# A change to a kernel

A Trainium2 kernel in raw Bass. Each change is traced through the code before it is run; then its result is given, and at the end why.

## The inputs

From the reference program:

~~~python
D_MODEL = 1024
BATCH = 1
SEQ = 256
DEPTH = 2
GRID_W = 64
CTX_LEN = 256
D_MIX = D_MODEL
HEAD_DIM = 64
ATT_W = D_MIX // 2
N_HEADS = ATT_W // HEAD_DIM
N_KV_HEADS = 2
GQA_GROUP = N_HEADS // N_KV_HEADS
KV_W = N_KV_HEADS * HEAD_DIM
CONV_W = D_MIX // 4
FOUR_W = D_MIX - ATT_W - CONV_W
FOUR_HEADS = 4
FOUR_HEAD_DIM = FOUR_W // FOUR_HEADS
CONV_K = 31
WINDOW = 128
BLOCK = 128
ROPE_BASE = 10000.0
EPS = 1e-6
NEG_INF = -1e30
SPLITS = (ATT_W, KV_W, KV_W, ATT_W, CONV_W, CONV_W, CONV_W, FOUR_W, FOUR_W)
IN_W = ATT_W + 2 * KV_W + ATT_W + 3 * CONV_W + 2 * FOUR_W
DEPTH_2 = 1
ROPE_THETA = 10000.0
RMS_EPS = 1e-6
Q_BLOCK = 128
A_HEADS = 8
A_KV_HEADS = 2
IDX_HEADS = 4
IDX_DIM = 64
TOPK_MAX = 256
B_PATTERNS = ((128, 1), (512, 4), (2048, 16))
B_N_GROUPS = 3
B_HEADS = 8
MEM_LEN = 256
M_HEADS = 4
M_HEAD_DIM = 128
BRANCH_WIDTH = 512
N_BRANCHES = 3
MOE_GROUPS = 4
EXPERTS_PER_GROUP = 4
N_EXPERTS = 16
MOE_TOPK = 2
EXPERT_HIDDEN = 512
IN_WIDTH = 6212
def setup_inputs(seed=0):
    out = dict(first_inputs(seed))
    for name, value in second_inputs(seed + 1).items():
        if name != "x":
            out[name + "_2"] = value
    return out
def setup_inputs(seed=0):
    import zlib
    import numpy as np
    out = dict(_drawn_inputs(seed))
    spreads = {}
    factors = {'attn_sink': 8.0,
     'conv_b': 3.333,
     'conv_ln_g': 4.75,
     'conv_ln_b': 3.989,
     'b_four': 4.503,
     'g_mem_2': 8.0,
     'b_gate_2': 2.725,
     'b_group_2': 29.84,
     'b_sub_2': 43.792,
     'g_final_2': 7.774,
     'g_ffn_2': 6.942}
    for name, (base, spread) in spreads.items():
        noise = np.random.default_rng([zlib.crc32(name.encode()), seed]).standard_normal(out[name].shape)
        drawn = base * np.exp(spread * noise) if base else spread * noise
        out[name] = jnp.asarray(drawn.astype(out[name].dtype))
    for name, factor in factors.items():
        out[name] = (out[name] * factor).astype(out[name].dtype)
    return out
~~~

## The kernel

This version passes the check below. Parts that the changes do not touch are left out, as marked.

~~~python
from contextlib import ExitStack
import numpy as np
import concourse.bass as bass
from concourse import mybir
ALU = mybir.AluOpType
ACT = mybir.ActivationFunctionType
AX = mybir.AxisListType
F32 = mybir.dt.float32
P = 128
D = 1024
KT = D // P
SEQ = 256
TT = SEQ // P
DEPTH = 2
# ... lines 15 to 22 left out
CB, CA, KK, VV, QQ, FU, GA, GC, GF = 0, 2, 4, 5, 6, 10, 12, 16, 18
# ... lines 24 to 32 left out
FIRST1 = [CB, CB + 1, CA, CA + 1, *ROPED1, GF, VV, FU, FU + 1, GF + 1]
TILES1 = [t for t in FIRST1 if t not in (VV, FU, FU + 1)]
GATES = IN1 - len(FIRST1)
FIRST_PAIRED = (4 + FIRST1.index(KK)) // 2
# ... lines 37 to 39 left out
LAG = {"l0": 2, "l1": 2, "abm": 2}
HELD = 6
# ... lines 42 to 72 stand in the diff
G_PART, G_READ, G_ADDED = V_PART + 7 * 3, V_READ + 5 * 3, V_ADDED + 3 * 3
G_WEIGHTS, G_TOKENS = V_WEIGHTS + 4 * 3, V_TOKENS + 4
# ... lines 75 to 77 left out
MIX_ORDER = (6, 7, 4, 5, 0, 1, 2, 3)
FIRST_IN2 = (4 + 14 + 4 * 8 + 6 + 2 * (KT + 2) + IN1) // 2
# ... lines 80 to 85 stand in the diff
UNIT = 2
SLOTS = 6
BASE = PADDED // UNIT
# ... lines 89 to 124 left out
N_C1 = _n
# ... lines 126 to 177 left out
def build(nc, w_stream, ada_in, x_in, mem_in, cols_in, wfour_in, wsmall_in, c0_in, c1_in, c2_in, slots_in, mv_kept, mem_kept, slots, rows, out):
    ctx = ExitStack()
    with ctx:
        def sb(name, shape):
            return ctx.enter_context(nc.sbuf_tensor(name, shape, F32))
        def sem(name):
            return ctx.enter_context(nc.semaphore(name))
        ring = sb("ring", [P, SLOTS, UNIT, KT * P])
        X = sb("X", [P, 2, KT, SEQ])
        H = sb("H", [P, 2, KT, SEQ])
        PR = sb("PR", [P, 2 * IN1, SEQ])
        UN = sb("UN", [P, 4352])
        Y = sb("Y", [P, 16, SEQ])
        NB = sb("NB", [P, 2048])
# ... lines 192 to 205 left out
        CW = sb("CW", [P, 4096])
# ... lines 207 to 228 left out
        P1 = PR.rearrange("p (t s) n -> p t s n", s=2)
# ... lines 230 to 247 left out
        E1 = PR.rearrange("p t n -> p (t n)")
        TK = E1[:, 0:2048].rearrange("p (t n) -> p t n", t=TT)
        TE = E1[:, 2048:3072].rearrange("p (k n) -> p k n", k=KT)
        SG = E1[:, 3072:3584]
        HT = c0[:, C0["ones_d"][0]:C0["tri"][1]].rearrange("p (k n) -> p k n", k=4)
        YS = E1[:, 4608:5632]
        SEL = E1[:, 5632:5888].rearrange("p (t n) -> p t n", t=TT)
        PX = E1[:, 5888:5888 + TT * EC].rearrange("p (t n) -> p t n", t=TT)
        MK1 = E1[:, 6032:6064].rearrange("p (t n) -> p t n", t=TT)
        CN = E1[:, 6064:6072]
        SW = X1[:, 0:256].rearrange("p (t n) -> p t n", t=TT)
        SWT = X1[:, 256:512]
        XT = H[:, 0, :, :].rearrange("p k n -> p (k n)").rearrange("p (t n) -> p t n", t=TT)
        YG = [Y.rearrange("p t n -> p (t n)")[:, q * D:(q + 1) * D] for q in range(4)]
        XG = YG[2].rearrange("p (t n) -> p t n", t=TT)
# ... lines 263 to 274 stand in the diff
        spare = [P1[:, t:t + 2, 1, :] for t in (0, 2, QQ, QQ + 2, FU, GA, GA + 2, GA + 4)]
        spare += [X1[:, QUARTER * q:QUARTER * (q + 1)].rearrange("p (a n) -> p a n", a=2) for q in range(4)]
        S_OUT += [spare[3 * n:3 * n + 3] for n in range(4)]
        V_T = [SP[:, 3072 * g:3072 * (g + 1)].rearrange("p (q k n) -> p q k n", q=3, k=4) for g in range(2)]
        V_T = [[x[:, q, :, :] for q in range(3)] for x in V_T]
        V_T.append([x.rearrange("p (k n) -> p k n", k=4) for x in (MORE[:, 0:1024], MORE[:, 1024:2048], X1[:, 1024:2048])])
        V_S = H[:, 1, :, :].rearrange("p k n -> p (k n)").rearrange("p (q k n) -> p q k n", q=4, k=4)
        G_S = [MORE[:, 512 * q:512 * (q + 1)] for q in range(4)] + [X1[:, 1024:1536], X1[:, 1536:2048]]
        G_S = [G_S[0:3], G_S[3:6]]
        M_S = [[E1[:, 512 * (3 * x + q):512 * (3 * x + q + 1)] for q in range(3)] for x in range(2)]
        G_T = NB.rearrange("p (q k n) -> p q k n", q=4, k=4)
# ... lines 286 to 303 left out
        sc = ctx.enter_context(nc.psum_tensor("sc", [P, 2, 1024], F32))
# ... lines 305 to 314 left out
        ada_landed = [sem(f"ada_landed{b}") for b in range(ADA_BLOCKS)]
# ... lines 316 to 334 left out
        lin_ready, lin_taken = sem("lin_ready"), sem("lin_taken")
# ... lines 336 to 338 left out
        fill_ready, fill_taken, gates_act, gated = (sem(n) for n in ("fill_ready", "fill_taken", "gates_act", "gated"))
# ... lines 340 to 343 left out
        roped, conv_done, conv_sq, conv_norm, conv_act, four_even, four_odd = (
            sem(n) for n in ("roped", "conv_done", "conv_sq", "conv_norm", "conv_act", "four_even", "four_odd"))
        weights_mixed, tokens_mixed, half_in = (sem(n) for n in ("weights_mixed", "tokens_mixed", "half_in"))
        quarter_made, quarter_read, quarter_added = (sem(n) for n in ("quarter_made", "quarter_read", "quarter_added"))
# ... lines 348 to 352 left out
        shifted = {n: sem(f"shifted_{n}") for n in ("l0", "l1")}
        four_ready, four_taken = sem("four_ready"), sem("four_taken")
# ... lines 355 to 375 left out
        def t1(name):
            return cb[:, slice(*C1[name])]
        def t2(name):
# ... lines 379 to 384 stand in the diff
        def out_half(x, p, s):
            return x[:, :, 0, s * P:(s + 1) * P] if p >= 4 else x[:, :, s, :]
# ... lines 387 to 391 left out
        def v_banks(g):
            return sc[:, g % 2, 0:SEQ], sc[:, g % 2, 512:512 + SEQ], aux[g % 2][:, 0:SEQ]
        def b_banks(c, x):
            a, b = 512 * (c % 2), 512 * ((c + 1) % 2)
            return sc[:, x, a:a + P], aux[x][:, 0:P], sc[:, x, b:b + P]
        def b_at(c, x, product):
            return B_PART + 14 * c + {1: 1, 2: 3, 6: 5, 5: 7, 7: 9, 3: 11, 4: 13}[product] + x
# ... lines 399 to 427 left out
        def item(q, ks, mask, vs, bank, scale, sink=None, to=None, qs=None):
# ... lines 429 to 483 left out
        turn = {}
        T_LAST = {}
        V_TURN = {}
        block = ctx.enter_context(nc.Block())
        @block.tensor
        def _(pe):
# ... lines 490 to 534 left out
            def unit_of_pair():
                u = at["block"] // UNIT
                at["block"] += UNIT
                at["owed"], at["open"] = at["owed"] + at["open"], 0
                pe.wait_ge(unit_in[u % SLOTS], 16 * (u // SLOTS + 1))
                return ring[:, u % SLOTS, :, :]
            def quarter(dst, left, right, start=True):
                for i in range(4):
                    part = left[:, i * P:(i + 1) * P] if len(left.shape) == 2 else left[:, i // 2, i % 2 * P:i % 2 * P + P]
                    m = mm(dst, part, right[:, i, :], start=start and i == 0, stop=i == 3, skip_group_check=True)
                    if i < 3:
                        frees(m)
                return m
            def paired_in(n):
                w, (s1, s2, s4) = unit_of_pair(), S_IN[n]
                lo, hi = LO_HI
                t1, t3, t2, t4 = T_IN
                alpha, beta, gamma = in_banks(n)
                if n < 2:
                    pe.wait_ge(open_taken, n + 1)
                    pe.wait_ge(aux_taken, at["aux"])
                    pe.wait_ge(fill_taken, ADA_BLOCKS)
                else:
                    pe.wait_ge(quarter_read, 5 * (n - 1))
                    pe.wait_ge(quarter_added, 3 * (n - 1))
                quarter(alpha, w[:, 0, lo], H[:, 0, 0:4, :]).then_inc(quarter_made, 1)
                quarter(beta, w[:, 0, hi], H[:, 0, 4:8, :]).then_inc(quarter_made, 1)
# ... lines 562 to 564 left out
                quarter(alpha, s2, t2, start=False).then_inc(quarter_made, 1)
                quarter(gamma, s1, t1).then_inc(quarter_made, 1)
                pe.wait_ge(quarter_read, 5 * n + 2)
                quarter(alpha, w[:, 1, lo], t3, start=False).then_inc(quarter_made, 1)
                pe.wait_ge(quarter_read, 5 * n + 3)
                pe.wait_ge(weights_mixed, 4 * n + 4)
                quarter(gamma, s4, H[:, 1, 4:8, :], start=False).then_inc(quarter_made, 1)
                pe.wait_ge(quarter_read, 5 * n + 4)
                pe.wait_ge(tokens_mixed, 4)
                quarter(alpha, w[:, 1, hi], t4, start=False).then_inc(quarter_made, 1)
                at["owed"] += 1
            def paired_out(first_p):
                couple = (first_p, first_p + 1)
                hi, lo = LO_HI
                layer = first_p // 4
                t1, t3, t2, t4 = T_OUT[layer]
                first, second = (out_half(YB, first_p, a) for a in range(2))
                w = {}
                for p in couple:
                    assert at["block"] // UNIT == FIRST_OUT[layer] + p % 4
                    w[p] = unit_of_pair()
                    if p % 4 >= 2:
                        pe.wait_ge(quarter_read, OUT_READ + out_at(p - 2, 4))
# ... lines 588 to 593 stand in the diff
                pe.wait_ge(gated, KT * layer + 4)
                for p in couple:
                    for i in (0, 1):
                        m = mm(out_banks(p)[0], w[p][:, 0, lo][:, i * P:(i + 1) * P], first[:, 4 + i, :], start=False, stop=i == 1,
                               skip_group_check=True)
                        if i == 0:
# ... lines 600 to 639 stand in the diff
                        if k0 == 0:
                            filling["w"] = block_of_weights()
                        for k in range(k0, k0 + PER_STEP[layer]):
                            m = mm(bank[:, 0:ns * SEQ], filling["w"][:, k, :], H[:, 0:ns, k, :],
# ... lines 644 to 646 left out
                    if k0 + PER_STEP[layer] == KT:
                        m.then_inc(fill_ready, 1)
                if layer == 0 and i in ADA_TURNS:
                    c = ADA_TURNS[i]
                    pe.wait_ge(fill_taken, ADA_BLOCKS + FILLS[0].index(("ada", c)) + 1)
                    ada_turned(c, SQ[:, c - 1, :])
            def mean_squares(*names):
# ... lines 654 to 656 left out
                for x, bank in enumerate(banks):
                    mm(bank[:, 0:SEQ], t0("ones_d"), SA[:, x * SEQ:(x + 1) * SEQ], start=True, stop=True).then_inc(lin_ready, 1)
# ... lines 659 to 688 left out
            def token_tiles(key, tiles, after_all=None):
                w = [unit_of_weights() for _ in range(2)]
                for n, (src, tt, width) in enumerate(tiles):
                    bank = lin_bank((*key, n))
                    last = after_all is None and n == len(tiles) - 1
# ... lines 694 to 700 left out
                    m.then_inc(lin_ready, 1)
# ... lines 702 to 893 left out
            def paired_values(g):
                lo, hi = (unit_of_weights() for _ in range(2))
                s1, s3, s2, s4 = (V_S[:, q, :, :] for q in range(4))
                t1, t2, t4 = V_T[g]
# ... lines 898 to 920 left out
            def paired_queries(c):
                lo, hi = LO_HI
                s1, s3, s2, s4 = (V_S[:, q, :, :] for q in range(4))
# ... lines 924 to 993 left out
            def paired_gates(c):
                lo, hi = LO_HI
                h11, h12 = H[:, 0, 0:4, 0:P], H[:, 0, 0:4, P:SEQ]
                h21, h22 = H[:, 0, 4:8, 0:P], H[:, 0, 4:8, P:SEQ]
                t1, t3, t2, t4 = (G_T[:, q, :, :] for q in range(4))
# ... lines 999 to 1067 left out
            def paired_merged():
                lo, hi = LO_HI
                h11, h12, h21, h22 = (H[:, 1, k:k + 4, a:a + P] for k in (0, 4) for a in (0, P))
                t1, t3, t2, t4 = (G_T[:, q, :, :] for q in range(4))
# ... lines 1072 to 1140 left out
            one, before = t0("tri")[:, P:2 * P], t0("tri")[:, 0:P]
# ... lines 1142 to 1323 left out
        def _(act):
# ... lines 1325 to 1332 left out
            def half_turned(bank):
                n = ropes[0]
                ropes[0] += 1
                if n >= 2:
                    act.wait_ge(roped, n - 1)
# ... lines 1338 to 1367 left out
            def attention(name, between):
# ... lines 1369 to 1371 left out
                for p in range(n_pairs + lag + 1):
                    between(2 * p)
                    for x in range(2):
# ... lines 1375 to 1382 left out
                        if p < n_pairs:
                            it, g = items[2 * p + x], first[name] + 2 * p + x
                            act.wait_ge(bias_ready, g + 1)
                            lo = 1
                            if it["sink"] is not None:
                                sinks += 1
                                act.wait_ge(sink_in, sinks)
                                lo = 0
                            n, buf = S_of(g)
                            e = buf[:, lo:1 + it["w"]]
# ... lines 1393 to 1395 left out
            def drain(n):
                return {2 * n + 1: MIX_ORDER[0:2], 2 * n + 3: MIX_ORDER[2:4], 2 * n + 5: MIX_ORDER[4:]}
# ... lines 1398 to 1403 stand in the diff
                    if what == "ada":
                        fn(SQ[:, x - 1, :], bank, ACT.Copy).then_inc(fill_taken, 1)
                    else:
                        ns = 2 - layer
                        fn(P1[:, GA + x, 0:ns, :], bank[:, 0:ns * SEQ], ACT.Copy).then_inc(fill_taken, 1)
# ... lines 1409 to 1416 left out
            fn(RV[:, 0, :], sc[:, 0, 0:TT], ACT.Sqrt, bias=col("eps")).then_inc(first_root, 1)
            fn(RT[:, 0, :], sc[:, 0, 256:512], ACT.Sqrt, bias=col("eps")).then_inc(mem_root, 1)
# ... lines 1419 to 1421 left out
            fn(RS[:, :], sc[:, 1, 0:512], ACT.Sqrt, bias=col("eps")).then_inc(first_root, 1)
            def ada_block(b):
                act.wait_ge(fill_ready, b + 1)
                fn(S1[:, b, 1:513], sc[:, b % 2, 512:1024], ACT.Copy).then_inc(fill_taken, 1)
# ... lines 1426 to 1429 left out
            for b in range(ADA_BLOCKS):
                act.wait_ge(mod_ready, b + 1)
                for k in (2 * b, 2 * b + 1):
                    act.wait_ge(normed["l0"], 2 * k + 2)
                    fn(H[:, 1, k, :], H[:, 1, k, :], ACT.Identity, bias=MOD[:, 0, k, 1:2], scale=GS[:, k, 1:2]).then_inc(shifted["l0"], 1)
# ... lines 1435 to 1444 left out
            def memory_again():
                act.dma_start(H[:, 1, :, :].rearrange("p k n -> p (k n)"), mem_kept).then_inc(keys_in, 16)
            def copied_keys(layer):
                for x in range(2):
                    act.wait_ge(keys_ready, 2 * layer + x + 1)
                    fn(PR[:, AT[MK + 2 * layer + x], :], sc[:, x, 0:SEQ], ACT.Copy).then_inc(keys_taken, 1)
            def paired_in(n):
# ... lines 1452 to 1454 left out
                fn(P1[:, t, 0, :], alpha, ACT.Copy).then_inc(quarter_read, 1)
                if n:
                    act.wait_ge(quarter_read, 5 * n)
                    half_turned(P1[:, PAIRED[n - 1][1], 0, :]).then_inc(half_in, 1)
                act.wait_ge(quarter_made, 7 * n + 3)
                fn(P1[:, t, 1, :], alpha, ACT.Copy).then_inc(quarter_read, 1)
                act.wait_ge(quarter_made, 7 * n + 4)
                if n >= 2:
                    act.wait_ge(quarter_added, 3 * (n - 2) + 2)
                fn(SA[:, n % 2 * SEQ:(n % 2 + 1) * SEQ], gamma, ACT.Copy).then_inc(quarter_read, 1)
                act.wait_ge(quarter_made, 7 * n + 5)
                fn(P1[:, u, 1, :], alpha, ACT.Copy).then_inc(quarter_read, 1)
                act.wait_ge(quarter_added, 3 * n + 1)
                half_turned(P1[:, t, 0, :]).then_inc(half_in, 1)
                act.wait_ge(quarter_made, 7 * n + 7)
                fn(P1[:, u, 0, :], alpha, ACT.Copy).then_inc(quarter_read, 1)
            for layer in range(DEPTH):
# ... lines 1472 to 1480 left out
                if layer == 1:
                    copied_keys(0)
                    for t in (CB, CB + 1):
                        take()
                        act.wait_ge(lin_taken, turn[L, t] + 1)
                        fn(P1[:, t, 0, :], P1[:, t, 0, :], ACT.Sigmoid).then_inc(glu_gates, 1)
                for t in TILES1[2:] if layer == 1 else TILES1:
# ... lines 1488 to 1505 left out
                    if layer == 0 and t == GF:
                        for l in range(DEPTH):
                            act.wait_ge(four_ready, l + 1)
                            fn(WF[:, l, 0, :, :].rearrange("p f n -> p (f n)"), sc[:, l, 512:1024], ACT.Copy).then_inc(four_taken, 1)
                            fn(WF[:, l, 1, :, :].rearrange("p f n -> p (f n)"), take()[:, :], ACT.Copy).then_inc(lin_taken, 1)
                    if layer == 0 and t in (CA, CA + 1):
                        act.wait_ge(open_ready, t - CA + 1)
                        fn(P1[:, t, 0:2, :], sc[:, t - CA, 0:512], ACT.Copy).then_inc(open_taken, 1)
# ... lines 1514 to 1519 left out
                    ins = fn(P1[:, t, 0:n, :], bank, ACT.Sigmoid if t < CA else ACT.Copy)
# ... lines 1521 to 1529 left out
                gate_steps = drain(len(STAGES[L]) // 2)
                def between(i):
# ... lines 1532 to 1542 stand in the diff
                                v_ = CV[:, t, 0:ns, :]
                                fn(v_, v_, ACT.Silu, bias=col(f"ln_b{layer}", t), scale=col(f"ln_g{layer}", t)).then_inc(conv_act, 1)
                        g = P1[:, GA + k, 0:ns, :]
# ... lines 1546 to 1551 left out
            for k in range(KT):
# ... lines 1553 to 1555 left out
                elif k == 0:
# ... lines 1557 to 1565 left out
            for t in range(IN2):
                if t == AV:
                    fn(SQ[:, 0, 0:SEQ], take()[:, 0:SEQ], ACT.Copy).then_inc(lin_taken, 1)
                elif BV <= t < BV + 12:
                    if t % 4 == 0:
# ... lines 1571 to 1578 left out
                        if g >= 2:
                            act.wait_ge(quarter_added, V_ADDED + 3 * (g - 2) + 2)
# ... lines 1581 to 1585 left out
                elif t in COUPLES:
# ... lines 1587 to 1590 left out
                    act.wait_ge(lin_taken, turn["in2", t - 1] + 1)
# ... lines 1592 to 1596 left out
                    for x in range(2):
                        act.wait_ge(quarter_made, b_at(c, x, 5))
                        if c:
                            act.wait_ge(quarter_added, b_added(c - 1, x, 5))
# ... lines 1601 to 1607 left out
                    for x in range(2):
                        act.wait_ge(quarter_added, b_added(c, x, 3))
# ... lines 1610 to 1735 left out
        def _(pool):
# ... lines 1737 to 1739 left out
            def mixed(n, u, lo, hi, to):
                w = ring[:, u % SLOTS, :, :]
                pool.wait_ge(unit_in[u % SLOTS], 16 * (u // SLOTS + 1))
                w11, w12, w21, w22 = w[:, 0, lo], w[:, 0, hi], w[:, 1, lo], w[:, 1, hi]
                if len(to[0].shape) == 3:
                    w11, w12, w21, w22 = (x.rearrange("p (a n) -> p a n", a=2) for x in (w11, w12, w21, w22))
                nc.gpsimd.tensor_tensor(to[0], w21, w22, ALU.add).then_inc(weights_mixed, 1)
                pool.wait_ge(weights_mixed, 4 * n + 1)
                nc.gpsimd.tensor_tensor(w21, w11, w21, ALU.subtract).then_inc(weights_mixed, 1)
                nc.gpsimd.tensor_tensor(to[1], to[0], w11, ALU.subtract).then_inc(weights_mixed, 1)
                pool.wait_ge(weights_mixed, 4 * n + 3)
                nc.gpsimd.tensor_tensor(to[2], w12, to[1], ALU.subtract).then_inc(weights_mixed, 1)
            for n in range(len(PAIRED)):
                pool.wait_ge(fill_ready, 3 if n == 0 else 4)
                if n == 0:
                    pool.wait_ge(normed["l0"], 4 * 3)
                    pool.wait_ge(shifted_x, 2 * 3)
# ... lines 1757 to 1776 stand in the diff
            pool.wait_ge(tokens_in, 16)
            pool.wait_ge(rows_in, 1)
# ... lines 1779 to 1799 left out
        def _(dve):
            v = nc.vector
            at = {"aux": 0, "step": 0, "sq": 0}
            def step(ins):
                at["step"] += 1
                ins.then_inc(dve_step, 1)
                return at["step"]
            def after(n):
                dve.wait_ge(dve_step, n)
# ... lines 1809 to 1826 left out
            def norm_both(layer):
                L = f"l{layer}"
                for streams in NORM_ORDER[layer]:
                    dve.wait_ge(lin_taken, turn[f"norm{streams[-1]}"] + 1)
# ... lines 1831 to 1881 left out
            def attention(name, between=lambda i: None):
# ... lines 1883 to 1895 left out
                def read(p):
                    for i in (2 * p, 2 * p + 1):
                        it, s, g = items[i], scored_first[name] + i, first[name] + i
                        if i >= HELD or g >= HELD and name != "abm":
                            dve.wait_ge(lin_ready, T_LAST[g - HELD] + 1)
# ... lines 1901 to 1923 left out
            for layer in range(DEPTH):
# ... lines 1925 to 1927 left out
                if layer == 0:
# ... lines 1929 to 1938 left out
                    for b in range(ADA_BLOCKS):
                        after(n_inverse)
                        for k in (2 * b, 2 * b + 1):
                            for s in range(2):
                                v.tensor_tensor(H[:, s, k, :], X[:, s, k, :], RI[:, s * SEQ:(s + 1) * SEQ], ALU.mult).then_inc(normed[L], 1)
                        modulation_of(b)
                        dve.wait_ge(normed[L], 4 * (b + 1))
                        for k in (2 * b, 2 * b + 1):
                            v.tensor_scalar(H[:, 0, k, :], H[:, 0, k, :], GS[:, k, 0:1], MOD[:, 0, k, 0:1],
                                            ALU.mult, ALU.add).then_inc(shifted_x, 1)
                        if b == 0:
                            dve.wait_ge(mem_root, 1)
                            inverted = step(v.reciprocal(RT[:, 1, :], RT[:, 0, :]))
                            dve.wait_ge(lin_ready, TT)
                            after(inverted)
                            for k in range(KT):
                                v.tensor_tensor(MG[:, k, :], MG[:, k, :], RT[:, 1, :], ALU.mult).then_inc(mem_normed, 1)
                    dve.wait_ge(shifted["l0"], KT)
                    dve.wait_ge(shifted_x, KT)
                    v.tensor_tensor(T_IN[0], H[:, 1, 0:4, :], H[:, 0, 0:4, :], ALU.subtract).then_inc(tokens_mixed, 1)
# ... lines 1959 to 1966 stand in the diff
                if layer == 0:
                    dve.wait_ge(open_taken, 2)
                else:
                    for t in (CB, CB + 1):
                        dve.wait_ge(lin_ready, turn[L, t] + 1)
                        v.tensor_copy(P1[:, t, 0, :], lin[turn[L, t] % 2][:, 0:SEQ]).then_inc(lin_taken, 1)
                    dve.wait_ge(glu_gates, 2)
                    dve.wait_ge(lin_taken, turn[L, CA + 1] + 1)
                dve.wait_ge(pads_ready, 1)
# ... lines 1976 to 1981 stand in the diff
                        k, t = taps.pop(0)
                        after(last[t])
# ... lines 1984 to 1989 left out
                        if taps:
                            last[t] = step(ins)
# ... lines 1992 to 1996 left out
                if layer == 0:
                    for q, (t, u) in enumerate(PAIRED):
# ... lines 1999 to 2004 left out
                        v.tensor_tensor(P1[:, t, 0, :], P1[:, t, 0, :], beta, ALU.add).then_inc(quarter_added, 1)
# ... lines 2006 to 2009 left out
                        v.tensor_tensor(P1[:, u, 1, :], P1[:, u, 1, :], SA[:, q % 2 * SEQ:(q % 2 + 1) * SEQ], ALU.add).then_inc(quarter_added, 1)
                        dve.wait_ge(quarter_made, 7 * q + 6)
                        v.tensor_tensor(P1[:, t, 1, :], P1[:, t, 1, :], gamma, ALU.add).then_inc(quarter_added, 1)
# ... lines 2013 to 2036 left out
                def conv_normed():
                    dve.wait_ge(lin_taken, turn[L, "var"] + 1)
                    after(step(v.reciprocal(RI[:, 0:n], RS[:, 0:n])))
# ... lines 2040 to 2046 stand in the diff
                        modulation(ADA_TURNS[2 * p - 1])
                    n_pairs = len(STAGES[L]) // 2
# ... lines 2049 to 2054 left out
                def gate_by(n_gate):
                    k = MIX_ORDER[n_gate]
                    dve.wait_ge(gates_act, KT * layer + n_gate + 1)
                    if k in (4, 5):
# ... lines 2059 to 2069 stand in the diff
                dve.wait_ge(tokens_mixed, tokens + 1)
                v.tensor_tensor(t2_, second_tokens[:, 0:4, :], t1_, ALU.subtract).then_inc(tokens_mixed, 1)
                v.tensor_tensor(t3_, second_tokens[:, 0:4, :], second_tokens[:, 4:8, :], ALU.subtract).then_inc(tokens_mixed, 1)
                dve.wait_ge(tokens_mixed, tokens + 2)
                v.tensor_tensor(t4_, first_tokens[:, 0:4, :], t2_, ALU.subtract).then_inc(tokens_mixed, 1)
                def joined(p, product, bank, s, t, before=None):
                    dve.wait_ge(quarter_made, OUT_PART + out_at(p, product))
                    if before:
                        dve.wait_ge(quarter_read, OUT_READ + out_at(p, before))
# ... lines 2079 to 2105 left out
                dve.wait_ge(quarter_read, OUT_READ + out_at(base + 3, 4))
            dve.wait_ge(aux_taken, at["aux"])
            for name, c, dst, gain in (("mix", slice(0, SEQ), H[:, 0], GG[:, 2, :]),
                                       ("fin1", slice(SEQ, 512), X[:, 0], col("final_g", 0, KT))):
                dve.wait_ge(lin_taken, turn[name] + 1)
# ... lines 2111 to 2115 left out
            def mixed_queries(c, x):
# ... lines 2117 to 2119 left out
                v.tensor_tensor(t1, w[:, 1, lo], w[:, 0, lo], ALU.subtract).then_inc(weights_mixed, 1)
                v.tensor_tensor(w[:, 1, lo], w[:, 1, hi], w[:, 1, lo], ALU.subtract).then_inc(weights_mixed, 1)
                dve.wait_ge(weights_mixed, n + 1)
                v.tensor_tensor(t2, w[:, 1, hi], t1, ALU.subtract).then_inc(weights_mixed, 1)
                dve.wait_ge(weights_mixed, n + 3)
                v.tensor_tensor(t4, w[:, 0, hi], t2, ALU.subtract).then_inc(weights_mixed, 1)
            for t in range(IN2):
# ... lines 2127 to 2162 left out
                    v.tensor_copy(AVT[:, :, :], take(("turn", ("in2", AV)))[:, 0:SEQ].rearrange("p (t n) -> p t n", t=TT)).then_inc(aux_taken, 1)
                if t == IQ:
                    def mixed_values(g):
                        lo, hi = (ring[:, u % SLOTS, :, :].rearrange("p b (k n) -> p (b k) n", n=512) for u in (FIRST_V + 2 * g, FIRST_V + 2 * g + 1))
                        for u in (FIRST_V + 2 * g, FIRST_V + 2 * g + 1):
                            dve.wait_ge(unit_in[u % SLOTS], 16 * (u // SLOTS + 1))
                        t1, t2, t4 = V_T[g]
# ... lines 2170 to 2177 left out
                    s1, s3, s2, s4 = (V_S[:, q, :, :] for q in range(4))
# ... lines 2179 to 2419 left out
            link(v.tensor_tensor(RF["both"], RF["first"], RF["second"], ALU.add))
            v.tensor_tensor(by_group(MK1), by_group(RF["both"]), over_group(RF["group"]), ALU.mult).then_inc(places_from, 1)
# ... lines 2422 to 2438 left out
            link(v.tensor_reduce(RF["sum"], RF["e"][:, :, 0:4], AX.X, ALU.add))
            link(v.scalar_tensor_tensor(out=RF["sum"], in0=e2, scalar=1.0, in1=RF["sum"], op0=ALU.add, op1=ALU.mult))
# ... lines 2441 to 2444 left out
            link(v.tensor_tensor(RF["both"], RF["weight1"], RF["weight2"], ALU.add))
            link(v.tensor_tensor(by_group(CM), by_group(RF["both"]), over_group(RF["group"]), ALU.mult))
# ... lines 2447 to 2490 left out
            def added(half):
# ... lines 2492 to 2555 left out
def kernel(**inputs):
# ... lines 2557 to 2568 left out
    nothing = np.full(HD - len(iw), a["w_in_2"].shape[2])
    in2 = np.concatenate([aq[grouped], ak, iq, ik, iw, nothing, bq, bk, mq[:3 * P], av, bv, mq[3 * P:]])
    def units(*blocks):
        b = np.concatenate(blocks)
        return b.reshape(len(b) // UNIT, UNIT, P, KT * P).transpose(0, 2, 1, 3).reshape(-1, P, UNIT * KT * P)
    order1 = FIRST1 + list(range(GA, GF))
    tok1 = np.concatenate([in1[P * t:P * t + P] for t in (VV, FU, FU + 1, GF + 1)])
    n = len(FIRST1)
    w_in_0, w_in_1 = (tiles_of(a["w_in"][l][:, in1], IN1)[order1] for l in range(DEPTH))
    for l, w in ((0, w_in_0), (1, w_in_1)):
# ... lines 2579 to 2583 left out
    w_mem[4:] = wide_of(a["w_mem_kv_2"][0][:, 512:])
    ada = [ada_of(a["w_ada"], c) for c in range(1, ADA_CHUNKS)]
# ... lines 2586 to 2592 stand in the diff
    gates = tiles_of(a["w_gate_2"][0], ADA)
    branches = [pairs_of(a["w_branch_2"][0, b][grouped] if b == 0 else a["w_branch_2"][0, b]) for b in range(3)]
# ... lines 2595 to 2605 left out
    w_stream = np.concatenate(head + [units(*stream), *tail]).reshape(N_UNITS, P, UNIT, KT * P)
# ... lines 2607 to 2650 left out
~~~

## The check

Each version is built for the chip and then run in the instruction-level simulator with its race detector on. The run must end, and the outputs must be finite and agree with the reference within bounds. A version can fail by a data race, a semaphore race, a deadlock, NaN or inf, wrong values, a read of memory that it has not written, or a refusal by the build. The simulator fills memory that was never written with NaN and refuses most reads of bytes that still belong to an earlier tile.

## Change 1, to the kernel above

~~~diff
--- before.py
+++ after.py
@@ -42,31 +42,30 @@
 TURNED = 6
 ADA_BLOCKS = 4
 ADA_CHUNKS = DEPTH * 6 // ADA_BLOCKS
-FILLS = ([("gate", 0), ("gate", 1), ("ada", 1), ("gate", 2), ("gate", 3), ("ada", 2), ("gate", 4), ("gate", 5)],
-         [("gate", t) for t in range(GATES)])
-SEQUENCE = (("gate", 0, 0, 4), ("ada", 1, 0, 2), ("gate", 1, 0, 4), ("ada", 1, 2, 2), ("gate", 2, 0, 4), ("ada", 2, 0, 2),
-            ("gate", 3, 0, 4), ("ada", 2, 2, 2), ("gate", 4, 0, 4), ("gate", 5, 0, 4))
+FILLS = ([("ada", 1), ("ada", 2)], [("gate", t) for t in range(GATES)])
+GATE_PAIRS = GATES // 2
+SEQUENCE = (("ada", 1, 0, 2), ("gate", 0, 0, 7), ("ada", 1, 2, 2), ("gate", 1, 0, 7), ("ada", 2, 0, 4), ("gate", 2, 0, 7))
 GATES_FROM = ADA_BLOCKS + sum(len(f) for f in FILLS)
-PIECES = ([(what, x, 2 * q) for what, x, a, n in SEQUENCE for q in range(a, a + n)],
+PIECES = ([(what, x, q if what == "gate" else 2 * q) for what, x, a, n in SEQUENCE for q in range(a, a + n)],
           [("gate", t, 4 * q) for t in range(GATES) for q in range(2)])
-FILL_STEPS = ([*PIECES[0][:30], None, *PIECES[0][30:]],
+FILL_STEPS = ([*PIECES[0][:11], None, *PIECES[0][11:14], None, *PIECES[0][14:26], None, PIECES[0][26], None, *PIECES[0][27:]],
               [*PIECES[1][:10], None, None, PIECES[1][10], None, None, None, PIECES[1][11]])
 ADA_TURNS = {13: 1, 25: 2}
 def fill_of(layer, what, x):
     n = ADA_BLOCKS + len(FILLS[0]) * layer + FILLS[layer].index((what, x))
     if layer:
         return n, n % 2, n - 1
-    bank = 1 if what == "ada" or x == GATES - 1 else 0
-    before = [fill_of(0, *f)[0] for f in FILLS[0][:n - ADA_BLOCKS] if (f[0] == "ada") == bank]
-    return n, bank, before[-1] + 1 if before else ADA_BLOCKS - 1 + bank
+    return n, 1, n
 NORM_ORDER = (((0, 1),), ((0,), (1,)))
 PAIRED = ((KK, QQ), (QQ + 1, QQ + 2), (QQ + 3, GF))
 QUARTER = 4 * P
 LO_HI = (slice(0, QUARTER), slice(QUARTER, 2 * QUARTER))
 FINAL = (0, 2, 1, 3, 4, 6, 5, 7)
-OUT_PART, B_PART = 7 * 3, 7 * 11
+F_PART, F_ADDED, F_MIX, F_TOKENS = 7 * 3, 3 * 3, 3, 4
+OUT_PART, B_PART = F_PART + 7 * GATE_PAIRS, F_PART + 7 * GATE_PAIRS + 7 * 8
+OUT_MIX, OUT_TOKENS = F_MIX + GATE_PAIRS, F_TOKENS + 2
 OUT_READ, B_READ = 5 * 3, 5 * 3 + 7 * 8
-B_ADDED, B_WEIGHTS, V_TOKENS = 3 * 3, 4 * 11, 4 * 3
+B_ADDED, B_WEIGHTS, V_TOKENS = F_ADDED + 7 * GATE_PAIRS, 4 * (OUT_MIX + 8), OUT_TOKENS + 4 * 2
 COUPLES = (BQ + 8, BK + 2, BK + 8)
 V_PART, V_READ = B_PART + 14 * len(COUPLES), B_READ + 10 * len(COUPLES)
 V_ADDED, V_WEIGHTS = B_ADDED + 6 * len(COUPLES), B_WEIGHTS + 8 * len(COUPLES)
@@ -80,6 +79,8 @@
 N_HEAD_BLOCKS = DEPTH * (ADA + IN1 + KT) - 4 * ADA_BLOCKS + IN2 + 8 + ADA + 12 + KT
 FIRST_OUT = (4 + len(FIRST1) + sum(n if what == "gate" else 4 * n for what, _, _, n in SEQUENCE if what == "ada") + GATES) // 2
 FIRST_OUT = (FIRST_OUT, FIRST_OUT + (KT + 2 + IN1) // 2)
+FILL_UNIT = [(4 + len(FIRST1)) // 2 + sum(1 if f[0] == "gate" else 2 * f[3] for f in SEQUENCE[:SEQUENCE.index(("gate", x, 0, 7))])
+             for x in range(GATE_PAIRS)]
 FIRST_GATE = (4 + 14 + 4 * 8 + 6 + 2 * (KT + 2) + IN1 + IN2 + EARLY + 1) // 2
 FIRST_V = (4 + 14 + 4 * 8 + 6 + 2 * (KT + 2) + IN1 + BV) // 2
 PADDED = N_HEAD_BLOCKS + N_HEAD_BLOCKS % 2
@@ -263,12 +264,14 @@
         S_IN = [[E1[:, a + QUARTER * q:a + QUARTER * (q + 1)] for q in range(3)] for a in (6144, 7680)]
         S_IN.append([E1[:, 512 * t:512 * (t + 1)] for t in (VV, FU, FU + 1)])
         H0 = H[:, 0, :, :].rearrange("p k n -> p (k n)")
-        spare = [E1[:, QUARTER * q:QUARTER * (q + 1)] for q in (0, 1, 2, 3, FU, FU + 1)]
+        spare = [E1[:, QUARTER * q:QUARTER * (q + 1)] for q in (FU, FU + 1)] + [NB[:, QUARTER * q:QUARTER * (q + 1)] for q in range(4)]
         spare += [H0[:, QUARTER * q:QUARTER * (q + 1)] for q in range(4)]
         spare += [CW[:, N_C1 + QUARTER * q:N_C1 + QUARTER * (q + 1)] for q in range(2)]
         S_OUT = [spare[3 * n:3 * n + 3] for n in range(4)]
         T_IN = Y.rearrange("p t n -> p (t n)").rearrange("p (q k n) -> p q k n", q=4, k=4)
-        T_IN = [T_IN[:, q, :, :] for q in range(4)]
+        T_IN = [*(T_IN[:, q, :, :] for q in range(3)), E1[:, 1024:2048].rearrange("p (k n) -> p k n", k=4)]
+        T_FILL = [E1[:, 0:1024].rearrange("p (k n) -> p k n", k=4), H[:, 1, 0:4, :], T_IN[2], T_IN[3]]
+        S_FILL = [E1[:, QUARTER * VV:QUARTER * (VV + 1)], *(CW[:, N_C1 + QUARTER * q:N_C1 + QUARTER * (q + 1)] for q in range(2))]
         T_OUT = SP[:, 4 * 772:].rearrange("p (q k n) -> p q k n", q=3, k=4)
         T_OUT = [FT, *(T_OUT[:, q, :, :] for q in range(3))]
         T_OUT = [T_OUT, [YB[:, k:k + 4, 1, a:a + P] for k in (0, 4) for a in (0, P)]]
@@ -379,6 +382,8 @@
             return cb[:, slice(*C2[name])]
         def in_banks(n):
             return sc[:, n % 2, 0:SEQ], aux[n % 2][:, 0:SEQ], sc[:, (n + 1) % 2, 512:512 + SEQ]
+        def fill_bank(n):
+            return sc[:, 0, 512 + n % 2 * SEQ:512 + (n % 2 + 1) * SEQ]
         def out_banks(p):
             n = P if p >= 4 else SEQ
             return lin[p % 2][:, 0:n], sc[:, p % 2, 0:n], sc[:, p % 2, 512:512 + n]
@@ -588,6 +593,8 @@
                     else:
                         pe.wait_ge(gated, KT * layer + 2)
                         pe.wait_ge(fill_taken, ADA_BLOCKS + len(FILLS[0]) + layer * len(FILLS[1]))
+                        if layer == 0:
+                            pe.wait_ge(quarter_added, F_ADDED + 7 * GATE_PAIRS)
                     for i in (2, 3):
                         frees(mm(out_banks(p)[0], w[p][:, 0, lo][:, i * P:(i + 1) * P], first[:, 4 + i, :], start=i == 2, stop=False,
                                  skip_group_check=True))
@@ -600,40 +607,75 @@
                             frees(m)
                     m.then_inc(quarter_made, 1)
                 for p in couple:
-                    pe.wait_ge(tokens_mixed, 4 * layer + 5)
-                    pe.wait_ge(weights_mixed, 4 * (len(PAIRED) + p) + 1)
+                    pe.wait_ge(tokens_mixed, OUT_TOKENS + 4 * layer + 1)
+                    pe.wait_ge(weights_mixed, 4 * (OUT_MIX + p) + 1)
                     quarter(out_banks(p)[2], S_OUT[p][0], t1).then_inc(quarter_made, 1)
                 pe.wait_ge(gated, KT * layer + KT)
                 for p in couple:
                     quarter(out_banks(p)[1], w[p][:, 0, hi], first[:, 0:4, :]).then_inc(quarter_made, 1)
                 for p in couple:
                     pe.wait_ge(quarter_read, OUT_READ + out_at(p, 1))
-                    pe.wait_ge(weights_mixed, 4 * (len(PAIRED) + p) + 3)
-                    pe.wait_ge(tokens_mixed, 4 * layer + 7)
+                    pe.wait_ge(weights_mixed, 4 * (OUT_MIX + p) + 3)
+                    pe.wait_ge(tokens_mixed, OUT_TOKENS + 4 * layer + 3)
                     quarter(out_banks(p)[0], S_OUT[p][1], t2, start=False).then_inc(quarter_made, 1)
                 for p in couple:
                     pe.wait_ge(quarter_read, OUT_READ + out_at(p, 6))
                     quarter(out_banks(p)[0], w[p][:, 1, lo], t3, start=False).then_inc(quarter_made, 1)
                 for p in couple:
                     pe.wait_ge(quarter_read, OUT_READ + out_at(p, 5))
-                    pe.wait_ge(weights_mixed, 4 * (len(PAIRED) + p) + 4)
+                    pe.wait_ge(weights_mixed, 4 * (OUT_MIX + p) + 4)
                     quarter(out_banks(p)[2], S_OUT[p][2], second[:, 0:4, :], start=False).then_inc(quarter_made, 1)
                 for p in couple:
                     pe.wait_ge(quarter_read, OUT_READ + out_at(p, 7))
-                    pe.wait_ge(tokens_mixed, 4 * layer + 8)
+                    pe.wait_ge(tokens_mixed, OUT_TOKENS + 4 * layer + 4)
                     quarter(out_banks(p)[0], w[p][:, 1, hi], t4, start=False).then_inc(quarter_made, 1)
                 at["owed"] += 2
             filling = {}
+            def gate_quarter(x, q):
+                n, (lo, hi), (s1, s2, s4), (t1, t3, t2, t4) = 7 * x + q, LO_HI, S_FILL, T_FILL
+                if q == 0:
+                    assert at["block"] // UNIT == FILL_UNIT[x]
+                    filling["w"] = unit_of_pair()
+                w = filling["w"]
+                if n == 0:
+                    pe.wait_ge(four_taken, 1)
+                    pe.wait_ge(quarter_added, F_ADDED)
+                if n >= 2:
+                    pe.wait_ge(quarter_added, F_ADDED + n - 1)
+                if q == 0:
+                    m = quarter(fill_bank(n), w[:, 0, lo], H[:, 0, 0:4, :])
+                if q == 1:
+                    m = quarter(fill_bank(n), w[:, 0, hi], H[:, 0, 4:8, :])
+                if q == 2:
+                    pe.wait_ge(weights_mixed, 4 * (F_MIX + x) + 1)
+                    pe.wait_ge(tokens_mixed, F_TOKENS + 1)
+                    m = quarter(fill_bank(n), s1, t1)
+                if q == 3:
+                    pe.wait_ge(weights_mixed, 4 * (F_MIX + x) + 3)
+                    m = quarter(fill_bank(n), s2, t2)
+                if q == 4:
+                    pe.wait_ge(tokens_mixed, F_TOKENS + 2)
+                    m = quarter(fill_bank(n), w[:, 1, lo], t3)
+                if q == 5:
+                    pe.wait_ge(weights_mixed, 4 * (F_MIX + x) + 4)
+                    m = quarter(fill_bank(n), s4, H[:, 1, 4:8, :])
+                if q == 6:
+                    m = quarter(fill_bank(n), w[:, 1, hi], t4)
+                    at["owed"] += 1
+                m.then_inc(quarter_made, 1)
             def fill(layer, i):
                 ns = 2 - layer
-                if i < len(FILL_STEPS[layer]) and FILL_STEPS[layer][i]:
-                    what, x, k0 = FILL_STEPS[layer][i]
+                step = FILL_STEPS[layer][i] if i < len(FILL_STEPS[layer]) else None
+                if layer == 0 and step and step[0] == "gate":
+                    gate_quarter(*step[1:])
+                elif step:
+                    what, x, k0 = step
                     n, b, taken = fill_of(layer, what, x)
                     bank = sc[:, b, 512:1024]
                     if k0 == 0:
                         pe.wait_ge(fill_taken, taken)
-                        if n in (ADA_BLOCKS, ADA_BLOCKS + 2):
-                            pe.wait_ge(four_taken, b + 1)
+                        if n == ADA_BLOCKS:
+                            pe.wait_ge(four_taken, 2)
                     if what == "ada":
                         m = ada_step(bank, k0)
                     else:
@@ -1398,6 +1440,8 @@
             def fill(layer, i):
                 if i < len(FILL_STEPS[layer]) and FILL_STEPS[layer][i] and FILL_STEPS[layer][i][2] + PER_STEP[layer] == KT:
                     what, x, _ = FILL_STEPS[layer][i]
+                    if layer == 0 and what == "gate":
+                        return
                     n, b, _ = fill_of(layer, what, x)
                     act.wait_ge(fill_ready, n + 1)
                     bank = sc[:, b, 512:1024]
@@ -1532,11 +1576,12 @@
                     if i == 2 * (len(STAGES[L]) // 2) - 1:
                         warm_up(ACT.Silu)
                     fill(layer, i)
-                    if layer == 0 and i == len(FILL_STEPS[0]) - 1:
-                        memory_again()
                     if i == 2 * (len(STAGES[L]) // 2):
                         act.wait_ge(fill_taken, ADA_BLOCKS + len(FILLS[0]) + layer * len(FILLS[1]))
                     for k in gate_steps.get(i, ()):
+                        if k == 4 and layer == 0:
+                            act.wait_ge(quarter_added, F_ADDED + 7 * GATE_PAIRS)
+                            memory_again()
                         if k == 4:
                             act.wait_ge(conv_norm, layer + 1)
                             for t in range(2):
@@ -1757,20 +1802,34 @@
                 else:
                     pool.wait_ge(tokens_mixed, 4)
                 mixed(n, FIRST_PAIRED + n, *LO_HI, S_IN[n])
+            pool.wait_ge(tokens_mixed, F_TOKENS)
+            nc.gpsimd.tensor_copy(T_FILL[0], T_IN[0]).then_inc(tokens_mixed, 1)
+            pool.wait_ge(lin_ready, turn["l0", GF + 1] + 1)
+            pool.wait_ge(tokens_mixed, F_TOKENS + 1)
+            nc.gpsimd.tensor_copy(T_FILL[1], T_IN[1]).then_inc(tokens_mixed, 1)
             pool.wait_ge(sinks_ready, 1)
+            mixed_before = {HELD: 0, 14: 1, 28: 2}
             for name in ("l0", "l1"):
                 for i, it in enumerate(STAGES[name]):
                     g = first[name] + i
+                    if g in mixed_before:
+                        x = mixed_before[g]
+                        if x:
+                            pool.wait_ge(quarter_made, F_PART + 7 * x - 1)
+                        mixed(F_MIX + x, FILL_UNIT[x], *LO_HI, S_FILL)
                     if g >= HELD:
                         pool.wait_ge(probs_ready, g - HELD + 1)
                     nc.gpsimd.tensor_copy(S_of(g)[1][:, 0:1], SK[:, it["sink"]:it["sink"] + 1]).then_inc(sink_in, 1)
                 layer = int(name == "l1")
                 if layer:
                     pool.wait_ge(normed["l1"], 2 * KT)
+                else:
+                    pool.wait_ge(conv_norm, 1)
+                    pool.wait_ge(roped, 5)
                 for n in range(4):
                     if n == 2:
-                        pool.wait_ge(tokens_mixed, 4 * layer + 8)
-                    mixed(len(PAIRED) + 4 * layer + n, FIRST_OUT[layer] + n, *LO_HI[::-1], S_OUT[4 * layer + n])
+                        pool.wait_ge(tokens_mixed, OUT_TOKENS + 4 * layer + 4)
+                    mixed(OUT_MIX + 4 * layer + n, FIRST_OUT[layer] + n, *LO_HI[::-1], S_OUT[4 * layer + n])
             nc.gpsimd.memset(MARK[:, 1:2], 0.0).then_inc(marked, 1)
             pool.wait_ge(marked, 1)
             pool.wait_ge(table_cleared, 16)
@@ -1959,8 +2018,6 @@
                     dve.wait_ge(tokens_mixed, 1)
                     v.tensor_tensor(T_IN[1], H[:, 1, 4:8, :], H[:, 1, 0:4, :], ALU.subtract).then_inc(tokens_mixed, 1)
                     v.tensor_tensor(T_IN[2], H[:, 1, 4:8, :], T_IN[0], ALU.subtract).then_inc(tokens_mixed, 1)
-                    dve.wait_ge(tokens_mixed, 3)
-                    v.tensor_tensor(T_IN[3], H[:, 0, 4:8, :], T_IN[2], ALU.subtract).then_inc(tokens_mixed, 1)
                 else:
                     gains(1)
                     norm_both(1)
@@ -1976,6 +2033,10 @@
                 last = {}
                 for t in range(2):
                     last[t] = step(v.tensor_tensor(U[:, t, 0:ns, PAD:PAD + SEQ], P1[:, CA + t, 0:ns, :], P1[:, CB + t, 0:ns, :], ALU.mult))
+                if layer == 0:
+                    after(last[1])
+                    dve.wait_ge(tokens_mixed, 3)
+                    v.tensor_tensor(T_IN[3], H[:, 0, 4:8, :], T_IN[2], ALU.subtract).then_inc(tokens_mixed, 1)
                 taps = [(k, t) for k in range(CONV_K) for t in range(2)]
                 def conv(n_taps):
                     for _ in range(min(n_taps, len(taps))):
@@ -2040,7 +2101,35 @@
                     for t in range(2):
                         ins = v.tensor_tensor(CV[:, t, 0:ns, :], CV[:, t, 0:ns, :], RI[:, 0:n].rearrange("p (s n) -> p s n", s=ns), ALU.mult)
                     ins.then_inc(conv_norm, 1)
+                def gate_quarter(x, q):
+                    n, added = 7 * x + q, F_ADDED + 7 * x
+                    bank, (c11, c12), (c21, c22) = fill_bank(n), *([P1[:, GA + 2 * x + f, s, :] for s in range(2)] for f in range(2))
+                    dve.wait_ge(quarter_made, F_PART + n + 1)
+                    if q == 0:
+                        v.tensor_copy(c12, bank).then_inc(quarter_added, 1)
+                    if q == 1:
+                        dve.wait_ge(quarter_added, added + 1)
+                        v.tensor_tensor(c11, c12, bank, ALU.add).then_inc(quarter_added, 1)
+                    if q == 2:
+                        v.tensor_copy(c22, bank).then_inc(quarter_added, 1)
+                    if q == 3:
+                        v.tensor_tensor(c12, c12, bank, ALU.add).then_inc(quarter_added, 1)
+                    if q == 4:
+                        dve.wait_ge(quarter_added, added + 4)
+                        v.tensor_tensor(c21, c12, bank, ALU.add).then_inc(quarter_added, 1)
+                        step(v.tensor_tensor(c12, c12, c22, ALU.add))
+                        dve.wait_ge(quarter_added, added + 5)
+                        joined_at[0] = step(v.tensor_tensor(c22, c22, c21, ALU.add))
+                    if q == 5:
+                        after(joined_at[0])
+                        v.tensor_tensor(c12, c12, bank, ALU.add).then_inc(quarter_added, 1)
+                    if q == 6:
+                        v.tensor_tensor(c21, c21, bank, ALU.add).then_inc(quarter_added, 1)
+                joined_at = [0]
                 def between(p):
+                    for i in (2 * p, 2 * p + 1):
+                        if layer == 0 and i < len(FILL_STEPS[0]) and FILL_STEPS[0][i] and FILL_STEPS[0][i][0] == "gate":
+                            gate_quarter(*FILL_STEPS[0][i][1:])
                     if p == 2:
                         conv_normed()
                     if layer == 0 and 2 * p - 1 in ADA_TURNS:
@@ -2059,11 +2148,13 @@
                         dve.wait_ge(conv_act, 2 * layer + k - 3)
                     branch = CV[:, k - 4, 0:ns, :] if k in (4, 5) else YB[:, k, 0:ns, :]
                     v.tensor_tensor(YB[:, k, 0:ns, :], branch, P1[:, GA + k, 0:ns, :], ALU.mult).then_inc(gated, 1)
+                if layer == 0:
+                    dve.wait_ge(tokens_mixed, F_TOKENS + 2)
                 attention(L, between)
                 dve.wait_ge(aux_taken, at["aux"])
                 for n_gate in range(4, KT):
                     gate_by(n_gate)
-                base, tokens = 4 * layer, 4 * layer + 4
+                base, tokens = 4 * layer, OUT_TOKENS + 4 * layer
                 first_tokens, second_tokens = (out_half(YB, base, a) for a in range(2))
                 t1_, t3_, t2_, t4_ = T_OUT[layer]
                 dve.wait_ge(gated, KT * layer + KT)
@@ -2586,7 +2677,7 @@
     first = [np.concatenate([a["w_ada"][0][:, m * D + 256 * b:m * D + 256 * b + 256] for m in range(2)], 1) for b in range(ADA_BLOCKS)]
     ada_in = np.stack(first).reshape(2 * ADA_BLOCKS, 4, P, 512).transpose(0, 2, 1, 3).reshape(2 * ADA_BLOCKS, P, 2048)
     n = len(FIRST1)
-    filled = [w_in_0[n + x:n + x + 1] if what == "gate" else ada[x - 1][4 * a:4 * (a + steps)] for what, x, a, steps in SEQUENCE]
+    filled = [w_in_0[n + 2 * x:n + 2 * x + 2] if what == "gate" else ada[x - 1][4 * a:4 * (a + steps)] for what, x, a, steps in SEQUENCE]
     head = [units(w_mem[4:], w_in_0[:n], *filled)]
     stream = [tiles_of(a["w_out"][0][of_heads], KT), w_mem[0:2], w_in_1, tiles_of(a["w_out"][1][of_heads], KT),
               w_mem[2:4], w_in_2]
~~~

### Trace

1. Hunks, in order.
- Constants: layer-0 `FILLS` keeps only the two ada chunks. Gates become three pairs of seven products in `SEQUENCE`, and `F_*`, `OUT_MIX`, `OUT_TOKENS` and `FILL_UNIT` are new.
- Buffers: `S_OUT` moves to FU, `NB`, H0 and the `CW` tail. `T_IN[3]` moves to E1 1024:2048, and `T_FILL` and `S_FILL` are new.
- PSUM: `fill_bank(n)` gives halves of `sc[:, 0, 512:1024]`.
- PE: `paired_out` waits are shifted, `gate_quarter` is new, and ada fill uses `sc[:, 1, 512:1024]`.
- ACT: gate fills are skipped, and `memory_again` moves to k == 4.
- Pool: two token copies, three mixes between sinks, waits on `conv_norm` and `roped`.
- DVE: `T_IN[3]` is made later, `gate_quarter` adds are new, and one wait is added before attention.
- Host: each gate pair is streamed as one unit.

2. Counts. `quarter_made`: 21 for the input pairs, 21 for the gates, 56 for the outputs, so `B_PART` = 98. `quarter_added`: 9 + 21 = 30 = `B_ADDED`; each gate pair increments at q 0 to 6 once (the two `step` ops in q 4 count on `dve_step`). `weights_mixed`: 4·(3+3+8) = 56 = `B_WEIGHTS`. `tokens_mixed`: 4, then pool 5 and 6, then 8 more, so `V_TOKENS` = 14. All agree.

3. Units. `FILL_UNIT` = 9+4 = 13, 13+1+4 = 18, 18+1+8 = 27. `FIRST_OUT[0]` = (4+14+32+6)/2 = 28, the unit after 27. `filled` takes tiles n+2x and n+2x+1, and GATES = 6. Order and size match.

4. Step list. PIECES has 2+7+2+7+4+7 = 29 entries and four Nones, so i runs 0 to 32. Gate 0 sits at 2..8. Gate 1 is at 12, 13, 14, 16..19. Ada 2 is at 20..23, gate 2 at 24..27, 29, 31, 32. Ada 1 ends at 10, before turn 13, and ada 2 ends at 23, before turn 25.

5. Are the pair's values right? q 0 puts A11·B11 in c12, and q 1 makes c11 = c12 + A12·B21. q 2 puts S1·T1 in c22, and q 3 adds S2·T2 to c12. q 4 makes c21 = c12 + S3·T3, then c12 += c22, then c22 += c21. q 5 adds S4·B22 to c12, and q 6 adds A22·(B21 − T2) to c21. With `T_IN[3]` = H21 − T2, the sign of the last is plus. This is the seven-product scheme, with t1, t3, t2, t4 in `T_FILL`'s order.

6. Do the DVE's own reads after writes wait? The Trainium skill's Vector page says the DRAIN does not make a same-engine read-after-write safe. q 1 waits `added + 1` for c12. q 4 waits `added + 4`, covering c22 and c12. The c22 sum waits `added + 5`, and q 5 runs `after(joined_at[0])`, a later step than the c12 one. Each has its line.

7. Token buffers. E1 1024:2048 is P1 tiles 2 and 3, that is CA. `after(last[1])` stands between the U products and the write. `T_FILL[0]` covers CB, and pool waits `tokens_mixed` 4, later than those products. `T_FILL[1]` overwrites H[:, 1, 0:4]; the wait on `lin_ready` for GF+1, last of FIRST1, puts it after the PE readers. `T_IN[2]` lies in YB 4, 5; ACT waits `quarter_added` 30 before k == 4, and `gate_by` waits `gates_act`. The same wait guards `memory_again`'s write of H[:, 1].

8. `tokens_mixed` now has two writers. DVE makes 1..4, pool waits 4 and makes 5, 6, and DVE waits `F_TOKENS + 2` before attention and increments to 7 only afterwards. No increments compete.

9. Scratch reuse. Pool waits `F_PART + 7x − 1`: 27 for x = 1, 34 for x = 2, the sixth product of the previous pair, the last to read s4. S3 is made in the ring; PE waits the mix's third count at q 3 before reading it at q 4, and the fourth at q 5 before the unit is given back. `S_OUT` n ≥ 2 waits `tokens_mixed` 10, after all gates. Earlier users of the `CW` tail and `NB` are in omitted lines.

10. Can pool and PE block each other? The mix before g = 6 needs unit 13 only; PE needs it at i = 4. The mix before g = 14 needs PE step 7 and sink 13 (`probs_ready` 8); PE needs it at 14. The mix before g = 28 needs step 18 and sink 27 (`probs_ready` 22), PE needs it at 26. Item 21 is in pair 10, while PE is in pair 13. The printed lines show no cycle.

11. Now `fill_bank`. `sc` is [P, 2, 1024] in F32, so a 2 KiB bank is 512 columns. For n even the product goes to columns 512:768, for n odd to 768:1024, both in one bank of `sc[:, 0]` and across all 128 partitions. Is PE kept out of this bank while DVE reads it? The guard is `if n >= 2: pe.wait_ge(quarter_added, F_ADDED + n - 1)`. For n = 2 it asks for 10, the `tensor_copy` of product 0. Product 1 is read by the add that makes 11.

12. First trips: DVE `between(1)` takes i = 2 and 3. It copies product 0 (10), waits that copy, and starts the add reading product 1 at columns 768:1024. The same value 10 lets PE issue product 2 at i = 4 into 512:768, `start=True`. Its other waits are `weights_mixed` 13 and `tokens_mixed` 5, neither made by that add. Middle: n = 8 (i = 13) waits 16, while product 7's read makes 17. Last: n = 20 (i = 32) waits 28, while product 19's read makes 29. Also n = 1 has no bank wait at all, against the read of product 0.

13. Could attention's waits supply the order? They would have to follow the DVE gate add; its lines are partly omitted, but transposes trail two pairs, so PE at pair 2 needs probabilities of pair 0 while DVE is in `between(1)`. No printed line gives the edge. Disjoint columns protect the data from overwriting, and clearing written bits harms no finished product. The skill's PSUM page says that two engines in one bank and quadrant collide whichever bytes they touch, and must be guarded by bank. `in_banks` and `out_banks` keep each concurrent product in its own bank; this one does not.

14. Weighing. Counts, algebra, token reuse and pool order hold. The one fault is the PE write of product n beside the DVE read of product n−1 in the bank `sc[:, 0, 512:1024]`, first possible in gate pair 0. It depends on whether the streams meet or the detector counts banks; a detector that compares bytes would let it through. The forecast is a PSUM bank conflict, with a considerable chance of passing.

Verdict before the run: it fails with a data race (chance of passing: 48 in 100).

### Result

The version failed with a data race.

~~~text
PsumBankConflict: PSUM bank conflict (core 0): DVE READ(sc) and the earlier PE WRITE(sc) both use PSUM bank 5, partitions 0-31, and nothing orders them: the earlier instruction is PE instruction #276 and engine DVE is only synchronized with PE instructions through #272.
Prior Instruction I-487 :  PE Matmult out=[dt.float32@sc_set+768:[[2048, 128], [1, 256]]] in=[dt.float32@H_set+1792:[[4096, 128], [1, 256]], dt.float32@ring_set+2944:[[12288, 128], [1, 128]]] start_tensor_calc=False stop_tensor_calc=True tile_size=(128, 128) tile_position=(0, 0)  update:S[quarter_made]++1
Current Instruction I-6983 : DVE TensorCopy wait:S[quarter_made]>=22 out=[dt.float32@PR_set+6400:[[10240, 128], [1, 256]]] in=[dt.float32@sc_set+512:[[2048, 128], [1, 256]]]  update:S[quarter_added]++1
~~~

## Trying a fix

Steps 11 and 12, including step 12's n = 1 remark: the read at `sc_set+512` with `quarter_made` >= 22 is the copy of product 0. PE #276 ends product 1 at `sc_set+768` in PSUM bank 5, beyond the #272 that DVE has waited for.

~~~diff
--- before.py
+++ after.py
@@ -385,4 +385,6 @@
         def fill_bank(n):
             return sc[:, 0, 512 + n % 2 * SEQ:512 + (n % 2 + 1) * SEQ]
+        def gates_before(i):
+            return sum(1 for f in FILL_STEPS[0][:i] if f and f[0] == "gate")
         def out_banks(p):
             n = P if p >= 4 else SEQ
@@ -632,5 +634,5 @@
                 at["owed"] += 2
             filling = {}
-            def gate_quarter(x, q):
+            def gate_quarter(i, x, q):
                 n, (lo, hi), (s1, s2, s4), (t1, t3, t2, t4) = 7 * x + q, LO_HI, S_FILL, T_FILL
                 if q == 0:
@@ -640,7 +642,5 @@
                 if n == 0:
                     pe.wait_ge(four_taken, 1)
-                    pe.wait_ge(quarter_added, F_ADDED)
-                if n >= 2:
-                    pe.wait_ge(quarter_added, F_ADDED + n - 1)
+                pe.wait_ge(quarter_added, F_ADDED + gates_before(i - i % 2))
                 if q == 0:
                     m = quarter(fill_bank(n), w[:, 0, lo], H[:, 0, 0:4, :])
@@ -668,5 +668,5 @@
                 step = FILL_STEPS[layer][i] if i < len(FILL_STEPS[layer]) else None
                 if layer == 0 and step and step[0] == "gate":
-                    gate_quarter(*step[1:])
+                    gate_quarter(i, *step[1:])
                 elif step:
                     what, x, k0 = step
@@ -2102,8 +2102,8 @@
                         ins = v.tensor_tensor(CV[:, t, 0:ns, :], CV[:, t, 0:ns, :], RI[:, 0:n].rearrange("p (s n) -> p s n", s=ns), ALU.mult)
                     ins.then_inc(conv_norm, 1)
-                def gate_quarter(x, q):
+                def gate_quarter(i, x, q):
                     n, added = 7 * x + q, F_ADDED + 7 * x
                     bank, (c11, c12), (c21, c22) = fill_bank(n), *([P1[:, GA + 2 * x + f, s, :] for s in range(2)] for f in range(2))
-                    dve.wait_ge(quarter_made, F_PART + n + 1)
+                    dve.wait_ge(quarter_made, F_PART + gates_before(i - i % 2 + 2))
                     if q == 0:
                         v.tensor_copy(c12, bank).then_inc(quarter_added, 1)
@@ -2130,5 +2130,5 @@
                     for i in (2 * p, 2 * p + 1):
                         if layer == 0 and i < len(FILL_STEPS[0]) and FILL_STEPS[0][i] and FILL_STEPS[0][i][0] == "gate":
-                            gate_quarter(*FILL_STEPS[0][i][1:])
+                            gate_quarter(i, *FILL_STEPS[0][i][1:])
                     if p == 2:
                         conv_normed()
~~~

PE now fills both halves only after every add of earlier pairs, and DVE reads neither half before both products of its pair are made, so the bank changes hands whole. PE never waits for the add of the same pair, which a plain wait for every previous add would need and could deadlock on. Counts stay unchanged. The remaining risk is a second fault in scratch reuse resting on omitted lines, such as the `CW` tail, `NB` or the output banks. Chance of passing: 68 in 100.

The patched version passed the check.

The run confirms that the new waits order every access to the shared bank that the check follows, without a deadlock; the patched version was not run on a chip. The patch cures the fault and keeps the seven products. It gives up the overlap of PE writes in one half with DVE reads in the other. That a wait for every earlier add "could deadlock" guesses at left-out attention lines; no run tried it.

## Why change 1 failed

The Trainium skill's PSUM page gives the rule: order two engines by bank and quadrant, not by bytes. Before the change each layer-0 fill used a whole bank, and at `k0 == 0` PE waited on `fill_taken` for ACT's copy of the previous fill there. That page measured a collision on disjoint columns as error 1004 with wrong reads, so a chip would be harmed if the accesses overlap.

The trace in hindsight. The forecast of a PSUM bank conflict was right. Steps 11 and 12 decided it and hold; the closing remark of step 12 is exactly the reported case. Step 13 rested partly on left-out attention lines; the message confirms only that no edge orders the write of product 1 against the read of product 0. Step 14 doubted whether the detector counts banks; it does. Step 9 left the earlier users of `NB` and the `CW` tail open. The patched version kept those buffers and passed, so the check found no second fault there.

To carry over. When a change splits one PSUM bank into halves as a double buffer between PE and DVE, check that every write by PE and every read by DVE in the same bank and quadrant are ordered one way or the other, the first two products included, since disjoint columns do not prevent a collision. Either the write waits for the read, or, as within a pair in the patch, the read waits until both products are written.
